# A change to a kernel

A Trainium2 kernel in raw Bass. Each change is traced through the code before it is run; then its result is given, and at the end why.

## The inputs

From the reference program:

~~~python
D_MODEL = 2048
BATCH = 1
SEQ = 256
DEPTH = 1
MIX_WIDTH = D_MODEL
DA_WIDTH = MIX_WIDTH // 2
RW_WIDTH = MIX_WIDTH - DA_WIDTH
DA_HEADS = 8
DA_V_DIM = DA_WIDTH // DA_HEADS
DA_QK_DIM = DA_V_DIM // 2
RW_HEAD_SIZE = 64
RW_HEADS = RW_WIDTH // RW_HEAD_SIZE
RW_DECAY_LORA = 64
RW_A_LORA = 64
RW_GATE_LORA = 160
IN_COLS = 3 * DA_WIDTH + 3 * RW_WIDTH
Q_BLOCK = 128
N_GROUPS = 4
EXPERTS_PER_GROUP = 8
N_EXPERTS = N_GROUPS * EXPERTS_PER_GROUP
TOP_K_IN_GROUP = 2
D_EXPERT = 512
MOE_BLOCK = 128
NORM_EPS = 1e-6
LN_X_EPS = 64e-5
kernel_name = 'hybrid_diffattn_rwkv7_hmoe'
_drawn_inputs = setup_inputs
def setup_inputs(seed: int = 0) -> dict:
    key = jax.random.key(seed)
    keys = iter(jax.random.split(key, 48))
    def nrm(shape, scale):
        return scale * jax.random.normal(next(keys), shape, jnp.float32)
    def uni(shape, lo, hi):
        return jax.random.uniform(next(keys), shape, jnp.float32, lo, hi)
    L, D = DEPTH, D_MODEL
    return {
        'x': nrm((BATCH, SEQ, D), 1.0),
        'g_mix': 1.0 + nrm((L, D), 0.02),
        'w_in': nrm((L, D, IN_COLS), D ** -0.5),
        'w_out': nrm((L, MIX_WIDTH, D), MIX_WIDTH ** -0.5),
        'da_lambda_q1': nrm((L, DA_QK_DIM), 0.1),
        'da_lambda_k1': nrm((L, DA_QK_DIM), 0.1),
        'da_lambda_q2': nrm((L, DA_QK_DIM), 0.1),
        'da_lambda_k2': nrm((L, DA_QK_DIM), 0.1),
        'da_subln_g': 1.0 + nrm((L, DA_V_DIM), 0.02),
        'rw_mu_x': uni((L, 3, D), 0.0, 1.0),
        'rw_mu_rkv': uni((L, 3, RW_WIDTH), 0.0, 1.0),
        'rw_w0': uni((L, RW_WIDTH), -2.5, 0.5),
        'rw_w1': nrm((L, D, RW_DECAY_LORA), D ** -0.5),
        'rw_w2': nrm((L, RW_DECAY_LORA, RW_WIDTH), 0.3 * RW_DECAY_LORA ** -0.5),
        'rw_a0': nrm((L, RW_WIDTH), 0.1),
        'rw_a1': nrm((L, D, RW_A_LORA), D ** -0.5),
        'rw_a2': nrm((L, RW_A_LORA, RW_WIDTH), 0.5 * RW_A_LORA ** -0.5),
        'rw_g1': nrm((L, D, RW_GATE_LORA), D ** -0.5),
        'rw_g2': nrm((L, RW_GATE_LORA, RW_WIDTH), RW_GATE_LORA ** -0.5),
        'rw_k_k': 0.85 + nrm((L, RW_WIDTH), 0.02),
        'rw_k_a': 1.0 + nrm((L, RW_WIDTH), 0.02),
        'rw_r_k': nrm((L, RW_HEADS, RW_HEAD_SIZE), 0.1),
        'rw_ln_w': 1.0 + nrm((L, RW_WIDTH), 0.02),
        'rw_ln_b': nrm((L, RW_WIDTH), 0.01),
        'g_ffn': 1.0 + nrm((L, D), 0.02),
        'moe_w_group': nrm((L, D, N_GROUPS), D ** -0.5),
        'moe_b_group': nrm((L, N_GROUPS), 0.01),
        'moe_w_expert': nrm((L, D, N_EXPERTS), D ** -0.5),
        'moe_b_expert': nrm((L, N_GROUPS, EXPERTS_PER_GROUP), 0.01),
        'moe_w_gate': nrm((L, N_EXPERTS, D, D_EXPERT), D ** -0.5),
        'moe_w_up': nrm((L, N_EXPERTS, D, D_EXPERT), D ** -0.5),
        'moe_w_down': nrm((L, N_EXPERTS, D_EXPERT, D), D_EXPERT ** -0.5),
        'g_final': 1.0 + nrm((D,), 0.02),
    }
def setup_inputs(seed=0):
    import zlib
    import numpy as np
    out = dict(_drawn_inputs(seed))
    spreads = {}
    factors = {'rw_k_k': 29.907,
     'rw_k_a': 3.26,
     'rw_ln_w': 4.867,
     'rw_ln_b': 17.551,
     'moe_b_group': 24.093,
     'moe_b_expert': 15.145,
     'g_final': 7.539,
     'da_lambda_k1': 4.476,
     'da_lambda_q2': 4.53,
     'da_subln_g': 8.0,
     'g_ffn': 3.457}
    for name, (base, spread) in spreads.items():
        noise = np.random.default_rng([zlib.crc32(name.encode()), seed]).standard_normal(out[name].shape)
        drawn = base * np.exp(spread * noise) if base else spread * noise
        out[name] = __import__('jax').numpy.asarray(drawn.astype(out[name].dtype))
    for name, factor in factors.items():
        out[name] = (out[name] * factor).astype(out[name].dtype)
    return out
~~~

## The kernel

This version passes the check below. Parts that the changes do not touch are left out, as marked.

~~~python
import math
from contextlib import ExitStack
import concourse.bass as bass
from concourse import mybir
ALU = mybir.AluOpType
ACT = mybir.ActivationFunctionType
AX = mybir.AxisListType
F32 = mybir.dt.float32
I32 = mybir.dt.int32
P = 128
S = 256
D = 2048
TT = S // P
L = 64
NC = S // L
KT = D // P
CW = 512
MW = D // 2
MT = MW // P
# ... lines 20 to 23 left out
B = 32
# ... lines 25 to 32 left out
        self.eng, self.sem, self.start, self.base, self.n = eng, sem, 0, 0, 0
    def mark(self, ins):
        ins.then_inc(self.sem, 1)
        self.n += 1
    def join(self):
        self.eng.wait_ge(self.sem, self.base + self.n)
# ... lines 39 to 44 left out
def one(p):
    return slice(p, p + 1) if isinstance(p, int) else bass.ds(p, 1)
def bcast(ap, n):
    return ap.unsqueeze(2).broadcast_to([ap.shape[0], ap.shape[1], n])
def hybrid_layer(nc, x, g_mix, w_in, w_out, da_lambda_q1, da_lambda_k1, da_lambda_q2, da_lambda_k2, da_subln_g,
# ... lines 50 to 52 left out
    with ExitStack() as ctx:
        def sb(name, shape, dt=F32):
            return ctx.enter_context(nc.sbuf_tensor(name, shape, dt))
        def sem(name):
            return ctx.enter_context(nc.semaphore(name))
        ps = ctx.enter_context(nc.psum_tensor("ps", [P, 8, CW], F32))
        ring = sb("ring", [P, MSLOTS * MSLOT])
        res = sb("res", [P, TT, D])
        xT = sb("xT", [P, KT, S])[:, :, :]
        oT = sb("oT", [P, KT, S])[:, :, :]
        wk = sb("wk", [P, 5376])
        ident = sb("ident", [P, P])
        same16 = sb("same16", [P, P])
        same32 = sb("same32", [P, P])
        same64 = sb("same64", [P, P])
        cross64 = sb("cross64", [P, P])
        causal = sb("causal", [P, 2, P])
        mask2 = sb("mask2", [P, 2, L])
# ... lines 71 to 76 stand in the diff
            n = 1
            for k in shape:
                n *= k
            v = ring[:, off:off + n]
# ... lines 81 to 83 left out
        def work(off, *shape):
            n = 1
            for k in shape:
                n *= k
            v = wk[:, off:off + n]
            if len(shape) == 2:
                v = v.rearrange("p (a b) -> p a b", a=shape[0])
            if len(shape) == 3:
                v = v.rearrange("p (a b c) -> p a b c", a=shape[0], b=shape[1])
            return v, off + n
# ... lines 94 to 98 left out
        lw, o = area(o, MT, S)
        asig, o = area(o, MT, S)
        gate, o = area(o, MT, S)
        otok, o = area(o, TT * MT, P)
        mixB, _ = area(o, KT, S)
# ... lines 104 to 106 left out
        mixA = oT
        diff, _ = area(ESLOTS * ESLOT + 2 * 3 * MT * S, KT, S)
        w1s, q = area(attn_area, KT, 64)
        a1s, q = area(q, KT, 64)
        g1s, q = area(q, KT, 160)
        w2s = otok.rearrange("p a b -> p (a b)")[0:64, 0:MW]
        a2s = otok.rearrange("p a b -> p (a b)")[64:128, 0:MW]
        g2a, q = work(0, MW)
        g2b, q = work(q, MW)
# ... lines 116 to 121 stand in the diff
        before = otok.rearrange("p a b -> p (a b)")[:, MW:MW + 4 * S].rearrange("p (a b) -> p a b", a=4)
        V_GMIX, V_MUX, V_MU, V_W0, V_A0 = 0, 16, 64, 88, 96
        V_KK, V_KA, V_RK, V_LNW, V_LNB, V_SUB = 104, 112, 120, 128, 136, 144
        NA_ROWS, NB_ROWS = 104, 41
        def col(c, n=1):
            return vec[:, c:c + n]
# ... lines 128 to 153 left out
        Gs = sb("Gs", [P, S])
        Gp = sb("Gp", [P, S])
        E2 = sb("E2", [P, S])
        spread = lw.rearrange("p a b -> p (a b)")[0:2 * MT, 0:MT * P]
# ... lines 158 to 177 left out
        eps6 = small[:, 6:7]
        epsln = small[:, 7:8]
        ss = small[:, 8:10]
        rs = small[:, 10:12]
# ... lines 182 to 185 left out
        rs2 = small[:, 28:30]
        osq, q = work(q, P)
        s_const = sem("constants_made")
        s_mask = sem("masks_made")
        s_x = [sem(f"x_tile_landed_{t}") for t in range(TT)]
# ... lines 191 to 193 left out
        s_ring = [sem(f"early_slot_landed_{s}") for s in range(ESLOTS)]
        s_free = sem("early_slots_read")
        v_own = sem("vector_own")
# ... lines 197 to 202 stand in the diff
        s_xT = sem("xT_ready")
        s_xTa = sem("xT_ready_by_scalar")
        s_pr = sem("rkv_block_projected")
        s_prA = sem("rkv_block_copied")
        s_mix = sem("lora_input_mixed")
        s_l1 = sem("lora_in_done")
        s_la = sem("lora_middle_ready")
        s_l2 = sem("lora_out_done")
        s_l3 = sem("lora_out_read")
# ... lines 212 to 292 left out
        G4 = P // B
        xe, q = place(0, 2, KT, B)
        xg, q = place(q, CW)
        partg, q = place(q, DE)
        silu, q = place(q, FT, B)
        hT, q = place(q, FT, B)
# ... lines 299 to 302 left out
        assert q <= KT * S
        gvec = oTf[:, KT * S - D:KT * S]
        yo, q = work(0, G4, CW)
        wr, _ = work(0, KT, NG + NE)
        wland, q0 = work(4764, KT * (NG + NE))
# ... lines 308 to 317 left out
        oh1, q = work(q, TT, NE)
        oh2, q = work(q, TT, NE)
        eqs, q = work(q, TT, NE)
# ... lines 321 to 327 stand in the diff
        falls, q = work(q, NE)
        UNITS = (S * 2) // B - 1
        XB = S // B - 1
# ... lines 331 to 337 left out
        ssb, q = work(q, TT, D // CW)
# ... lines 339 to 407 left out
        RB = 3 * MW // CW
# ... lines 409 to 411 left out
        xn = oT.rearrange("p k s -> p (k s)").rearrange("p (t d) -> p t d", t=TT)
# ... lines 413 to 421 left out
        def _(sp):
            def load_rkv(n, first=False):
                for kq in range(4):
                    if not first:
                        sp.wait_ge(s_free, n * 4 + (kq - 3))
                    sp.dma_start(eslot[kq].rearrange("p (k n) -> p k n", k=KQ),
                                 w_in_t[:, kq * KQ:(kq + 1) * KQ, bass.ds(n * CW + RW0, CW)]).then_inc(s_ring[kq], 16)
            for t in range(TT):
                sp.dma_start(res[:, t, :], x[0, t * P:(t + 1) * P, :]).then_inc(s_x[t], 16)
# ... lines 431 to 434 left out
            sp.dma_start(w2s, rw_w2[0]).then_inc(s_lora2, 16)
            sp.dma_start(a2s, rw_a2[0]).then_inc(s_lora2, 16)
            sp.dma_start(g2a, rw_g2[0, 0:P, :]).then_inc(s_lora2, 16)
            sp.dma_start(g2b[0:32, :], rw_g2[0, P:P + 32, :]).then_inc(s_lora2, 16)
            with sp.Fori(1, RB) as n:
                load_rkv(n)
            with sp.Fori(0, MT) as p:
                for kq in range(4):
                    sp.wait_ge(s_free, p * 4 + (4 * RB + kq - 3))
                    sp.dma_start(eslot[kq][:, 0:KQ * QC].rearrange("p (k n) -> p k n", k=KQ),
                                 w_in_t[:, kq * KQ:(kq + 1) * KQ, bass.ds(p * QC, QC)]).then_inc(s_ring[kq], 16)
            def load_out(half, blocks, slots):
                for s in slots:
                    j = blocks[s // 2]
                    sp.wait_ge(s_free, WO + 8 * (1 - half) + 4 * (j // 2) + s - 3)
# ... lines 450 to 464 left out
            sp.dma_start(gvec, g_ffn.broadcast_to([P, D])).then_inc(m_gv, 16)
# ... lines 466 to 488 left out
            for n in range(MSLOTS + 7 * 4 * CHUNKS, NE * CHUNKS):
                sp.wait_ge(m_read, n - MSLOTS + 1)
                s = (n + LEAD) % MSLOTS
                load_chunk(s, slice(n // CHUNKS, n // CHUNKS + 1), n % CHUNKS, m_ring[s])
# ... lines 493 to 503 left out
            for n in range(2 * TT):
                sp.wait_ge(m_fo, n + 1)
                t, cols = n // 2, slice(n % 2 * D // 2, (n % 2 + 1) * D // 2)
                sp.dma_start(out[0, t * P:(t + 1) * P, cols], hg[:, t, cols]).then_inc(s_out, 16)
            sp.wait_ge(s_out, 16 * 2 * TT)
        @block.gpsimd
        def _(pool):
            g = nc.gpsimd
            own = Tally(pool, s_const)
            own.mark(g.memset(ident[:, :], 0.0))
# ... lines 514 to 516 left out
            g.memset(eps6, 1e-6).then_inc(s_mask, 1)
            g.memset(epsln, 64e-5).then_inc(s_mask, 1)
            own.join()
            own.mark(g.affine_select(out=ident[:, :], in_=ident[:, :], compare_op=ALU.not_equal, fill=1.0,
# ... lines 521 to 526 left out
                own.mark(g.affine_select(out=causal[:, j, :], in_=ones[:, :], compare_op=ALU.is_ge, fill=0.0,
                                         base=j - 1, pattern=[[1, P]], channel_multiplier=-1))
            own.join()
            for v, w in blocks:
# ... lines 531 to 536 stand in the diff
                                     same64[:, hi].unsqueeze(1).broadcast_to([P, 2, L]), ALU.mult))
            own.mark(g.tensor_tensor(cross64[:, :], same64[:, :], same32[:, :], ALU.subtract))
            own.mark(g.tensor_copy(headcol[:, 2 * MT - 2:2 * MT].unsqueeze(2), same64[:, :].rearrange("p (h c) -> p h c", h=2)[:, :, 0:1]))
            own.join()
            own.mark(g.tensor_tensor(same32[:, :], same32[:, :], same16[:, :], ALU.subtract))
# ... lines 542 to 552 stand in the diff
                if not first:
                    pool.wait_ge(r_tk, n * 2 - 1)
                g.tensor_copy(vst, projR[:, one(n + 2 * MT), :]).then_inc(r_vst, 1)
            def copy_factors(n, par):
# ... lines 557 to 577 left out
            def stage(h):
                for j, dst in enumerate((q1, k1, v1)):
                    g.tensor_copy(dst, projA[:, bass.ds(h + j * MT, 1), :]).then_inc(t_st, 1)
            stage(0)
            for m in range(MT):
                bonus = projR[:, 2 * MT + m, :]
                g.tensor_scalar(bonus, bonus, col(V_LNB + m), None, ALU.add).then_inc(s_bg, 1)
            pool.wait_ge(s_bg, MT)
            bonus = projR[:, 2 * MT:3 * MT, :]
            g.tensor_tensor(bonus, bonus, gate, ALU.mult).then_inc(s_bg, 1)
# ... lines 588 to 604 left out
            g.iota(iotai, pattern=[[0, G4], [1, B]], base=1, channel_multiplier=0).then_inc(m_io, 1)
# ... lines 606 to 608 left out
            g.tensor_copy(wr[:, :, 0:NG], wland[:, 0:KT * NG].rearrange("p (k n) -> p k n", k=KT)).then_inc(m_wr, 1)
            g.tensor_copy(wr[:, :, NG:NG + NE], wland[:, KT * NG:].rearrange("p (k n) -> p k n", k=KT)).then_inc(m_wr, 1)
        @block.tensor
        def _(pe):
            mm = pe.matmul
            pe.wait_ge(s_mask, 3)
# ... lines 615 to 629 stand in the diff
            pe.wait_ge(s_vec, 1)
            for k in (KT - 2, KT - 1):
# ... lines 632 to 652 stand in the diff
            pe.wait_ge(s_mix, KT * 2)
            for k in range(KT):
                mm(ps[0:64, 4, 0:S], w1s[:, k, :], mixA[:, k, :], start=(k == 0), stop=(k == KT - 1))
                last = mm(ps[64:128, 4, 0:S], a1s[:, k, :], mixB[:, k, :], start=(k == 0), stop=(k == KT - 1),
                          tile_position=(0, 64))
# ... lines 658 to 686 stand in the diff
                    pe.wait_ge(s_sq, m // 2 + 1)
                last = mm(ps[:, 4 + m // 2, (m % 2) * S:(m % 2 + 1) * S], same64[:, :], tmp[:, m, :], start=True, stop=True)
                if m % 2:
                    last.then_inc(s_nrm, 1)
            heads = [slice(0, L), slice(L, P)]
            def products(q, par):
                pe.wait_ge(r_prep, q + 1)
                for j in range(2):
                    for cc in range(2):
                        c = 2 * j + cc
                        for n, f in enumerate((Bts[par], Kts[par])):
                            for h, rows in enumerate(heads):
# ... lines 699 to 705 left out
            def each(lhs, rhs, width):
                for c in range(NC):
                    for h, rows in enumerate(heads):
                        last = mm(ps[rows, 2 * h, c * width:(c + 1) * width], lhs[rows, c, :], rhs(rows, c), start=True, stop=True)
                return last
            def inverse(q, n):
# ... lines 712 to 715 left out
                elif n < 4:
# ... lines 717 to 723 left out
                elif n in (4, 6):
# ... lines 725 to 796 left out
            def project(p, par, step):
                for i in (2 * step, 2 * step + 1):
                    c, kq, half = i // 8, i // 2 % 4, i % 2
                    if c == 0 and half == 0:
                        pe.wait_ge(s_ring[kq], p * 16 + (16 * RB + 16))
                    if kq == 0 and half == 0:
                        pe.wait_ge(s_paA, p * 3 + c + 2)
                        if c == 1:
                            pe.wait_ge(s_prA, 4 * RB + 4)
# ... lines 806 to 815 left out
            for i in range(16):
                c, kq = i // 4, i % 4
                if i == 4:
                    pe.wait_ge(s_prA, 4 * RB)
# ... lines 820 to 826 left out
                if c == 0:
                    pe.wait_ge(s_ring[kq], (RB - 1) * 16 + 16)
                if kq == 0:
                    if c < 2:
                        pe.wait_ge(s_nst, c + 3)
                    else:
                        pe.wait_ge(s_prA, 4 * RB + c - 1)
# ... lines 834 to 842 left out
            pe.wait_ge(s_prA, 4 * RB + 3)
# ... lines 844 to 930 left out
            def turn_block(n):
                pe.wait_ge(m_xh, n + 1)
                for c in range(4):
                    cols = xh[:, n % 2, n // 2 * CW:(n // 2 + 1) * CW].rearrange("p (q k) -> p k q", k=4)
# ... lines 935 to 961 left out
            def gather(n, b, u, picks=2):
                pe.wait_ge(m_s, b * 8 + (2 * u + picks))
                for t in range(TT):
                    for c in range(G4):
                        half = xh[:, t, c // 2 * (D // 2):(c // 2 + 1) * (D // 2)].rearrange("p (q k) -> p k q", k=8)
                        last = mm(ps[c * B:(c + 1) * B, 0, :], pick[:, t, u * B:(u + 1) * B],
                                  half[:, c % 2 * 4:c % 2 * 4 + 4, :], start=(t == 0), stop=(t == TT - 1),
                                  tile_position=(0, c * B))
                last.then_inc(m_g, 1)
            def turn_tokens(n):
                pe.wait_ge(m_xg, n + 1)
                for c in range(CW // P):
                    last = pe.transpose(ps[:, 0, c * P:(c + 1) * P], xg[:, c * P:(c + 1) * P], ident[:, :])
                last.then_inc(m_xt2, 1)
            def turn_picks(b, cols=slice(0, P)):
                pe.wait_ge(m_sg, b * 8 + 8)
                pe.wait_ge(m_add, b * 8 + 4)
                for t in range(TT):
                    last = pe.transpose(ps[cols, 4, t * P:(t + 1) * P], pickg[:, t, cols], ident[:, :])
                last.then_inc(m_gt, 1)
            def gate_up(s, par, j):
                w = mslot(s, 8, DE)
                for kq in range(2):
                    for c in range(G4):
                        k = 4 * kq + c
                        last = mm(ps[c * B:(c + 1) * B, 1 + j % 2, :], xe[:, par, 8 * (j // 2) + k, :], w[:, k, :],
                                  start=(j < 2 and kq == 0), stop=(j >= 2 and kq == 1), tile_position=(0, c * B))
                return last
            def fold(n):
                pe.wait_ge(m_ya, n + 1)
                pe.wait_ge(m_yv, n + 1)
# ... lines 993 to 999 stand in the diff
                w = mslot(s, 2, D)
                for f in range(2):
                    for c in range(G4):
                        last = mm(ps[c * B:(c + 1) * B, 3, :], hT[:, 2 * d + f, :], w[:, f, c * CW:(c + 1) * CW],
                                  start=(d == 0 and f == 0), stop=(d == 1 and f == 1), tile_position=(0, c * B))
                return last
            def scatter(b, t, rows=slice(0, P)):
# ... lines 1007 to 1009 left out
            def expert(i, u, last_one):
# ... lines 1011 to 1023 left out
                fold(n)
# ... lines 1025 to 1051 left out
            with pe.If(units > 0):
                with pe.Fori(0, UNITS) as u:
                    with pe.If(units > u):
                        n = u + NE
                        gather(n, u + NB, 0, picks=2 * G4)
                        turn_picks(u + NB, slice(0, B))
# ... lines 1058 to 1062 left out
                        fold(n)
# ... lines 1064 to 1069 left out
                        for t in range(TT):
                            scatter(u + NB, t, slice(0, B))
                    pe.sem_inc(m_turn, 1)
        @block.scalar
        def _(act):
            a = nc.scalar
            own = Tally(act, a_own)
            load_rows(act, rows_a, ((g_mix, KT), (rw_mu_x, 3 * KT), (rw_mu_rkv, 3 * MT), (rw_w0, MT), (rw_a0, MT)))
            act.sem_inc(s_prA, 4)
            act.sem_inc(s_paA, 3)
            act.wait_ge(s_mask, 2)
            own.mark(a.activation(small[:, 31:32], eps6, ACT.Sqrt))
# ... lines 1082 to 1090 stand in the diff
            act.dma_start(lamrow[:, 3, :], da_lambda_k2.broadcast_to([P, 64])).then_inc(s_lam, 16)
            act.wait_ge(s_vec, 1)
            for b in (1, 3, 5, 7):
                act.wait_ge(s_xt, b + 1)
                for k in (2 * b, 2 * b + 1):
                    a.activation(xT[:, k, :], ps[:, b, (k % 2) * S:(k % 2 + 1) * S], ACT.Copy,
                                 scale=col(V_GMIX + k)).then_inc(s_xTa, 1)
            def rkv_copies(n):
                for c in range(4):
# ... lines 1100 to 1103 left out
                    a.copy(projR[:, one(n * 4 + c), :], ps[:, c, 0:S]).then_inc(s_prA, 1)
# ... lines 1105 to 1108 left out
            act.wait_ge(s_l1, 1)
            a.activation(tta[0:64, :], ps[0:64, 4, 0:S], ACT.Tanh).then_inc(s_la, 1)
            a.copy(tta[64:128, :], ps[64:128, 4, 0:S]).then_inc(s_la, 1)
            rkv_copies(2)
# ... lines 1113 to 1131 stand in the diff
                a.activation(tmp[:, 2 * b:2 * b + 2, :], ps[:, 4 + b, :].rearrange("p (a b) -> p a b", a=2),
                             ACT.Sqrt).then_inc(s_nst, 1)
            second = slice(L, P)
            both = (slice(0, L), second)
            def exps(n):
                act.wait_ge(r_g, n + 1)
                a.activation(E2[:, :], Gs[:, :], ACT.Exp, scale=-1.0)
# ... lines 1139 to 1142 left out
            def power(q, n):
                act.wait_ge(r_sq, q * 4 + n + 1)
                width = (L, 2 * L, 2 * L)[n]
                a.copy(Wm[second, :, :], ps[second, 2, 0:NC * width].rearrange("p (c t) -> p c t", c=NC)[:, :, 0:L]).then_inc(r_sqa, 1)
            def merge(q, j):
                act.wait_ge(r_m, q * 2 + j + 1)
                for h, rows in enumerate(both):
                    last = a.copy(Mm[rows, :, :], chunks(ps[rows, 2 * h, 0:S]))
                last.then_inc(r_ma, 1)
            def token_vb(q, par):
                act.wait_ge(r_tk, q * 2 + 1)
                for h, rows in enumerate(both):
                    last = a.copy(tokss[par][rows, 0:2, :, :].rearrange("p a c i -> p (a c i)"), ps[rows, 2 * h, :])
                last.then_inc(r_tka, 1)
            def token_k(q, par):
                act.wait_ge(r_tk, q * 2 + 2)
                for h, rows in enumerate(both):
                    last = a.copy(tokss[par][rows, 2, :, :].rearrange("p c i -> p (c i)"), ps[rows, 4 + h, S:2 * S])
                last.then_inc(r_tka, 1)
            def last_block_copy(c):
# ... lines 1163 to 1166 left out
                a.copy(projR[:, (RB - 1) * 4 + c, :], ps[:, 6 + c % 2, 0:S]).then_inc(s_prA, 1)
# ... lines 1168 to 1184 left out
            def solve_copy(p, par, k):
# ... lines 1186 to 1188 left out
                if phase < 2:
                    a.copy((Rs, SA)[phase][second, :], at).then_inc(r_sw, 1)
                else:
                    a.activation(Hs[(c + 1) % 2][second, :], at, ACT.Copy, scale=hscs[par][second, c:c + 1]).then_inc(r_sw, 1)
            def qkv_copy(p, par, c):
# ... lines 1194 to 1197 left out
                a.copy(projA[:, one(p * 3 + c), :], ps[:, 6 + (par + c) % 2, 0:S]).then_inc(s_paA, 1)
            def pair(p, par, more=True, prep=True):
# ... lines 1200 to 1219 left out
                a.copy(oT[second, one(p + MT), :], ps[second, 3, 0:S]).then_inc(r_yw, 1)
# ... lines 1221 to 1223 left out
            for b in range(4):
                act.wait_ge(s_cen, b + 1)
                a.activation(tmp[:, 2 * b:2 * b + 2, :], oT[:, MT + 2 * b:MT + 2 * b + 2, :], ACT.Square).then_inc(s_csq, 1)
# ... lines 1227 to 1230 left out
            a.activation(Gs[0:2 * MT, :], ps[0:2 * MT, 4, 0:S], ACT.Sqrt, bias=epsln[0:2 * MT, :],
                         scale=1.0 / 64).then_inc(s_gsd, 1)
            act.sem_inc(t_osq, 1)
            act.sem_inc(s_uov, 2)
            with act.Fori(0, MT) as h:
                act.wait_ge(t_vt, h + 1)
                a.copy(vtok.rearrange("p a b -> p (a b)"), ps[:, 2, 0:S]).then_inc(t_vta, 1)
                act.wait_ge(t_mx, h + 1)
                for t, cs in enumerate((slice(0, P), slice(P, 3 * P))):
                    for c in range(2):
                        last = a.activation(pw[:, c, cs], sc[:, c, cs], ACT.Exp, bias=mx[:, 2 * t + c:2 * t + c + 1],
                                            scale=0.125, accum_out=ssm[:, 2 * t + c:2 * t + c + 1])
                last.then_inc(t_p, 1)
                act.wait_ge(t_at, h + 1)
                a.copy(aT.rearrange("p a b -> p (a b)"), ps[:, 3, 0:3 * P]).then_inc(t_ata, 1)
                act.wait_ge(t_ov, h + 1)
                for t in range(TT):
                    act.wait_ge(t_osq, h * 2 + (t + 1))
                    a.activation(osq, otok[:, bass.ds(h + t * MT, 1), :], ACT.Square,
                                 accum_out=ssq[:, bass.ds(h + t * MT, 1)]).then_inc(t_osq, 1)
            act.wait_ge(t_osq, 2 * MT + 1)
            a.activation(rst, ssq, ACT.Sqrt, bias=eps6, scale=1.0 / P).then_inc(s_sst, 1)
            for b in (1, 3):
                act.wait_ge(s_ot, b + 1)
                a.activation(oT[:, 2 * b:2 * b + 2, :].rearrange("p a b -> p (a b)"), ps[:, b, :], ACT.Copy,
                             scale=subg).then_inc(s_oT, 1)
# ... lines 1257 to 1260 left out
            for n in range(2 * D // CW):
# ... lines 1262 to 1264 left out
                a.activation(scratch, res[:, t, j * CW:(j + 1) * CW], ACT.Square,
                             accum_out=ssb[:, t, j:j + 1]).then_inc(m_ss, 1)
                act.wait_ge(m_xt, n + 1)
                a.copy(xtr[:, n % 2, :, :].rearrange("p a b -> p (a b)"), ps[:, n % 4, :]).then_inc(m_xa, 1)
            squares = xh
            act.wait_ge(m_sm, 1)
            a.activation(rs, ss, ACT.Sqrt, bias=eps6, scale=1.0 / D).then_inc(m_sd, 1)
# ... lines 1272 to 1275 left out
            def tokens(n):
                act.wait_ge(m_g, n + 1)
                a.copy(xg, ps[:, 0, :]).then_inc(m_xg, 1)
# ... lines 1279 to 1282 left out
            def turned_picks(b, rows=slice(0, P)):
                act.wait_ge(m_gt, b + 1)
                a.copy(pickT[rows, :, :].rearrange("p a b -> p (a b)"), ps[rows, 4, 0:S]).then_inc(m_gtc, 1)
# ... lines 1286 to 1296 left out
            def outputs(n, u):
                act.wait_ge(m_read, n * CHUNKS + CHUNKS)
                a.copy(yo[u * B:(u + 1) * B, 0, :], ps[0:B, 3, :])
                a.copy(yo[u * B:(u + 1) * B, 1, :], ps[B:2 * B, 3, :]).then_inc(m_ya, 1)
# ... lines 1301 to 1318 left out
            act.dma_start(gfin, g_final.rearrange("(a d) -> a d", a=1).broadcast_to([P, D])).then_inc(m_gf, 16)
            act.wait_ge(m_tab, 1)
            units = act.value_load(unit_i[0:1, UNITS:UNITS + 1], min_val=0, max_val=UNITS)
            with act.If(units > 0):
                with act.Fori(0, UNITS) as u:
                    with act.If(units > u):
                        n = u + NE
                        tokens(n)
                        turned_picks(u + NB, slice(0, B))
# ... lines 1328 to 1332 left out
            own.mark(a.activation(small[:, 31:32], eps6, ACT.Sqrt))
            for t in range(TT):
                act.wait_ge(m_fin, 1)
                a.activation(squares[:, t, :], res[:, t, :], ACT.Square, accum_out=ss[:, t:t + 1]).then_inc(m_fs, 1)
                act.wait_ge(m_fs, t + 1)
                a.activation(rs[:, t:t + 1], ss[:, t:t + 1], ACT.Sqrt, bias=eps6, scale=1.0 / D).then_inc(m_fd, 1)
        @block.vector
# ... lines 1340 to 1350 stand in the diff
            own.mark(v.tensor_scalar(omka, col(V_KA, MT), -1.0, 1.0, ALU.mult, ALU.add))
            own.mark(v.tensor_scalar(subg, col(V_SUB), 1.0 - LAM0, None, ALU.mult))
            for b in (0, 2, 4, 6):
                dve.wait_ge(s_xt, b + 1)
                for k in (2 * b, 2 * b + 1):
                    v.tensor_scalar(xT[:, k, :], ps[:, b, (k % 2) * S:(k % 2 + 1) * S], col(V_GMIX + k), None,
                                    ALU.mult).then_inc(s_xT, 1)
            dve.wait_ge(s_xT, 8)
            dve.wait_ge(s_xTa, 8)
# ... lines 1360 to 1362 left out
            for j, mix in enumerate((mixA, mixB, mixA)):
                if j == 2:
                    dve.wait_ge(s_l1, 1)
                for k in range(KT):
                    v.scalar_tensor_tensor(mix[:, k, :], diff[:, k, :], col(V_MUX + j * KT + k), xT[:, k, :],
                                           ALU.mult, ALU.add).then_inc(s_mix, 1)
            dve.wait_ge(s_lam, 64)
            for j in range(2):
                v.tensor_tensor_reduce(out=lamrow[:, 2 * j, :], in0=lamrow[:, 2 * j, :], in1=lamrow[:, 2 * j + 1, :],
                                       scale=1.0, scalar=0.0, op0=ALU.mult, op1=ALU.add,
                                       accum_out=ldot[:, j:j + 1]).then_inc(s_ld, 1)
# ... lines 1374 to 1377 left out
            def mix_block(n):
                dve.wait_ge(s_prA, 4 * n + 8)
                src = projR[:, 4 * n:4 * n + 4, :]
                own.join()
                own.mark(v.tensor_tensor(before[:, :, 1:S], src[:, :, 0:S - 1], src[:, :, 1:S], ALU.subtract))
                own.mark(v.tensor_scalar(before[:, :, 0:1], src[:, :, 0:1], -1.0, None, ALU.mult))
                own.join()
                for m in range(4):
                    own.mark(v.scalar_tensor_tensor(src[:, m, :], before[:, m, :], col(V_MU + 4 * n + m), src[:, m, :],
# ... lines 1387 to 1396 left out
            dve.wait_ge(s_l3, 3 * MT)
# ... lines 1398 to 1408 left out
            def mix_last(m):
                dve.wait_ge(s_prA, 4 * RB + m + 1)
                src = projR[:, 4 * (RB - 1) + m, :]
# ... lines 1412 to 1599 left out
            for h in range(MT):
# ... lines 1601 to 1615 left out
                for t, cs in enumerate((slice(0, P), slice(P, 3 * P))):
# ... lines 1617 to 1633 left out
            add_rwkv_tile(MT - 1)
            for b in (0, 2):
                dve.wait_ge(s_ot, b + 1)
                v.tensor_scalar(oT[:, 2 * b:2 * b + 2, :].rearrange("p a b -> p (a b)"), ps[:, b, :], subg, None,
# ... lines 1638 to 1648 stand in the diff
                    dve.wait_ge(s_uo, 4 + j + 1)
                else:
                    dve.wait_ge(s_free, WO + 8 + 2 * j + 2)
                at = res[:, t, j * CW:(j + 1) * CW]
# ... lines 1653 to 1670 left out
            dve.wait_ge(m_ss, 2 * D // CW + 1)
            v.tensor_reduce(ss, ssb, AX.X, ALU.add).then_inc(m_sm, 1)
            dve.wait_ge(m_sd, 1)
            own.mark(v.reciprocal(rs2, rs))
# ... lines 1675 to 1677 left out
            for t in range(TT):
                own.mark(v.scalar_tensor_tensor(lg[:, t, :], ps[:, 6 + t, 0:NG + NE], rs2[:, t:t + 1], br, ALU.mult,
# ... lines 1680 to 1698 left out
            def pick_tokens(e0):
                for u in range(G4):
                    for t in range(TT):
                        v.tensor_scalar(pick[:, t, u * B:(u + 1) * B], iota4[:, 0:B], slot[:, t, one(e0 + u)],
                                        rs2[:, t:t + 1], ALU.is_equal, ALU.mult).then_inc(m_s, 1)
# ... lines 1704 to 1712 left out
            def outputs(n, u):
                dve.wait_ge(m_read, n * CHUNKS + CHUNKS)
                v.tensor_copy(yo[u * B:(u + 1) * B, 2, :], ps[2 * B:3 * B, 3, :])
                v.tensor_copy(yo[u * B:(u + 1) * B, 3, :], ps[3 * B:4 * B, 3, :]).then_inc(m_yv, 1)
# ... lines 1717 to 1797 left out
            for t in range(TT):
                v.tensor_tensor(hg[:, t, :], res[:, t, :], gfin, ALU.mult).then_inc(m_hg, 1)
# ... lines 1800 to 1803 left out
                for half in range(2):
                    at = hg[:, t, half * D // 2:(half + 1) * D // 2]
                    v.tensor_scalar(at, at, rs2[:, t:t + 1], None, ALU.mult).then_inc(m_fo, 1)
# ... lines 1807 to 1829 left out
~~~

## The check

Each version is built for the chip and then run in the instruction-level simulator with its race detector on. The run must end, and the outputs must be finite and agree with the reference within bounds. A version can fail by a data race, a semaphore race, a deadlock, NaN or inf, wrong values, a read of memory that it has not written, or a refusal by the build. The simulator fills memory that was never written with NaN and refuses most reads of bytes that still belong to an earlier tile.

## Change 1, to the kernel above

~~~diff
--- before.py
+++ after.py
@@ -71,6 +71,8 @@
         again = sb("again", [P, S])
         ones = sb("ones", [P, P])
         headcol = sb("headcol", [P, 2 * (2 * MT) - 2])
+        fold32 = sb("fold32", [P, 32])
+        ssv = sb("ssv", [P, 2 * TT])
         vec = sb("vec", [P, 161])
         small = sb("small", [P, 48])
         def area(off, *shape):
@@ -116,6 +118,7 @@
         tta, q = work(q, S)
         tga, q = work(q, S)
         tgb, q = work(q, S)
+        tgp, q = work(q, S)
         rows_a, q = work(q, P)
         rows_b, q = work(q, P)
         lamrow, q = work(q, 4, 64)
@@ -197,6 +200,7 @@
         a_own = sem("scalar_own")
         s_vecT = sem("vector_rows_turned")
         s_vec = sem("vectors_ready")
+        s_hsq = sem("x_half_squares_ready")
         s_std = sem("x_std_ready")
         s_xn = sem("xn_ready")
         s_xt = sem("xn_turned")
@@ -321,7 +325,6 @@
         mk, q = work(q, TT, NE)
         gk, q = work(q, TT, NE)
         slot, q = work(q, TT, NE)
-        folds, q = work(q, 2 * B)
         iota4, q = work(q, P)
         iotai, _ = work(q, P)
         iotai = iotai.bitcast(I32)
@@ -531,6 +534,7 @@
                 own.mark(g.affine_select(out=v, in_=v, compare_op=ALU.is_ge, fill=0.0, base=w - 1,
                                          pattern=[[w, P // w], [0, w]], channel_multiplier=-1))
             own.join()
+            g.tensor_tensor(fold32[:, :], ident[:, 0:32], ident[:, 32:64], ALU.add).then_inc(s_mask, 1)
             lo, hi = slice(0, L), slice(L, P)
             own.mark(g.tensor_tensor(mask2[:, :, :], causal[:, :, lo], same64[:, lo].unsqueeze(1).broadcast_to([P, 2, L]), ALU.mult))
             own.mark(g.tensor_tensor(again[:, 0:P].rearrange("p (a b) -> p a b", a=2), causal[:, :, hi],
@@ -542,11 +546,14 @@
             own.mark(g.tensor_tensor(mask2[:, :, :], mask2[:, :, :], again[:, 0:P].rearrange("p (a b) -> p a b", a=2), ALU.add))
             own.mark(g.tensor_tensor(cross64[:, lo], cross64[:, lo], cross64[:, hi], ALU.add))
             own.join()
+            own.mark(g.tensor_tensor(fold32[:, :], fold32[:, :], ident[:, 64:96], ALU.add))
             own.mark(g.memset(again[:, :], 1.0))
             own.mark(g.tensor_tensor(same16[:, lo], same16[:, lo], same16[:, hi], ALU.add))
             own.mark(g.tensor_tensor(same32[:, lo], same32[:, lo], same32[:, hi], ALU.add))
             own.join()
             own.mark(g.memset(again[:, :].rearrange("p (c t) -> p c t", t=L)[:, :, 0:1], 0.0))
+            own.mark(g.tensor_tensor(fold32[:, :], fold32[:, :], ident[:, 96:128], ALU.add))
+            own.join()
             g.tensor_tensor(same16[:, hi], ident[:, lo], ident[:, hi], ALU.add).then_inc(s_mask, 1)
             def stage_v(n, first=False):
                 pool.wait_ge(r_prep, n + 1)
@@ -615,15 +622,17 @@
             def turn(k, t):
                 return pe.transpose(ps[:, k // 2, (k % 2) * S + t * P:(k % 2) * S + (t + 1) * P],
                                     xn[:, t, k * P:(k + 1) * P], ident[:, :])
-            pe.wait_ge(s_xn, 1)
             for k in range(KT - 2):
+                if k % 8 == 0:
+                    pe.wait_ge(s_xn, k // 8 + 1)
                 turn(k, 0)
             pe.wait_ge(s_rows, 16 * ROW_LOADS)
             pe.transpose(vec_ps[:, 0:NA_ROWS], rows_a[0:NA_ROWS, :], ident[0:NA_ROWS, 0:NA_ROWS])
             pe.transpose(vec_ps[:, NA_ROWS:NA_ROWS + NB_ROWS], rows_b[0:NB_ROWS, :],
                          ident[0:NB_ROWS, 0:NB_ROWS]).then_inc(s_vecT, 1)
-            pe.wait_ge(s_xn, TT)
             for k in range(KT - 2):
+                if k % 8 == 0:
+                    pe.wait_ge(s_xn, k // 8 + 3)
                 last = turn(k, 1)
                 if k % 2:
                     last.then_inc(s_xt, 1)
@@ -632,21 +641,26 @@
                 for t in range(TT):
                     last = turn(k, t)
             last.then_inc(s_xt, 1)
-            def rkv_block(n):
+            def rkv_block(n, fold=False, outs=False):
                 for kq in range(4):
-                    pe.wait_ge(s_xT, 2 * max(kq, 1) + 2)
-                    pe.wait_ge(s_xTa, 2 * max(kq, 1) + 2)
+                    pe.wait_ge(s_xT, 2 * kq + 2)
+                    pe.wait_ge(s_xTa, 2 * kq + 2)
                     pe.wait_ge(s_ring[kq], n * 16 + 16)
                     wv = eslot[kq].rearrange("p (k n) -> p k n", k=KQ)
                     for c in range(4):
                         if kq == 0:
                             pe.wait_ge(s_prA, n * 4 + c + 1)
+                        if kq == 0 and outs:
+                            pe.wait_ge(s_l3, 2 * MT + MT // 2 + c + 1)
                         for k in range(KQ):
                             last = mm(ps[:, c, 0:S], wv[:, k, c * P:(c + 1) * P], xT[:, kq * KQ + k, :],
                                       start=(kq == 0 and k == 0), stop=(kq == 3 and k == KQ - 1))
                         if kq == 3 and c < 3:
                             last.then_inc(s_pr, 1)
                     last.then_inc(s_free, 1)
+                    if fold and kq == 0:
+                        pe.wait_ge(s_la, 4)
+                        mm(ps[0:32, 6, 0:S], fold32[:, :], tgp, start=True, stop=True).then_inc(s_l1, 1)
             with pe.Fori(0, 2) as n:
                 rkv_block(n)
             pe.wait_ge(s_lora1, 16 * 3)
@@ -658,29 +672,35 @@
             last.then_inc(s_l1, 1)
             rkv_block(2)
             pe.wait_ge(s_mix, KT * 3)
-            for c, (a, b) in enumerate(((0, 128), (128, 160))):
-                for k in range(KT):
-                    last = mm(ps[0:b - a, 5 + c, 0:S], g1s[:, k, a:b], mixA[:, k, :], start=(k == 0), stop=(k == KT - 1))
-                last.then_inc(s_l1, 1)
-            rkv_block(3)
+            for k in range(KT):
+                last = mm(ps[:, 5, 0:S], g1s[:, k, 0:128], mixA[:, k, :], start=(k == 0), stop=(k == KT - 1))
+            last.then_inc(s_l1, 1)
+            for kq in range(4):
+                for c in range(4):
+                    last = mm(ps[c * 32:(c + 1) * 32, 6, 0:S], g1s[:, 4 * kq + c, 128:160], mixA[:, 4 * kq + c, :],
+                              start=(kq == 0), stop=(kq == 3), tile_position=(0, c * 32))
+            last.then_inc(s_l1, 1)
+            rkv_block(3, fold=True)
             pe.wait_ge(s_lora2, 16 * 4)
-            pe.wait_ge(s_la, 4)
-            n = 0
-            for m in range(MT):
-                cols = slice(m * P, (m + 1) * P)
-                for j in range(3):
-                    bank = 4 + n % 4
-                    if n >= 4:
-                        pe.wait_ge(s_l3, n - 3)
-                    if j == 2:
-                        mm(ps[:, bank, 0:S], g2a[:, cols], tga[:, :], start=True, stop=False)
-                        last = mm(ps[:, bank, 0:S], g2b[0:32, cols], tgb[0:32, :], start=False, stop=True)
-                    else:
-                        rows = (slice(0, 64), slice(64, 128))[j]
-                        last = mm(ps[:, bank, 0:S], (w2s, a2s)[j][:, cols], tta[rows, :], start=True, stop=True)
-                    last.then_inc(s_l2, 1)
-                    n += 1
-            rkv_block(4)
+            pe.wait_ge(s_la, 5)
+            for half in range(2):
+                for i in range(MT):
+                    m, j, bank = 4 * half + i // 2, i % 2, (4 + i) % 8 if half == 0 else i
+                    if half == 1:
+                        pe.wait_ge(s_l3, i + 5)
+                    elif i >= 4:
+                        pe.wait_ge(s_prA, 4 * 4 + i - 3)
+                    rows = (slice(0, 64), slice(64, 128))[j]
+                    mm(ps[:, bank, 0:S], (w2s, a2s)[j][:, m * P:(m + 1) * P], tta[rows, :], start=True,
+                       stop=True).then_inc(s_l2, 1)
+                for i in range(4):
+                    m, bank = 4 * half + i, 4 * (1 - half) + i
+                    pe.wait_ge(s_l3, 12 * half + (i + 1))
+                    mm(ps[:, bank, 0:S], g2a[:, m * P:(m + 1) * P], tga[:, :], start=True, stop=False)
+                for i in range(4):
+                    m, bank = 4 * half + i, 4 * (1 - half) + i
+                    mm(ps[:, bank, 0:S], g2b[0:32, m * P:(m + 1) * P], tgb[0:32, :], start=False, stop=True).then_inc(s_l2, 1)
+            rkv_block(4, outs=True)
             pe.wait_ge(s_l3, 3 * MT)
             for m in range(MT):
                 if m % 2 == 0:
@@ -993,7 +1013,7 @@
                 for c, part in enumerate((partg, partu)):
                     pe.wait_ge(m_p, n * 2 + c + 1)
                     for f in range(FT):
-                        last = mm(ps[:, 3, (2 * f + c) * B:(2 * f + c + 1) * B], part[:, f * P:(f + 1) * P], folds[:, 0:B],
+                        last = mm(ps[:, 3, (2 * f + c) * B:(2 * f + c + 1) * B], part[:, f * P:(f + 1) * P], fold32[:, :],
                                   start=True, stop=True)
                 last.then_inc(m_sel, 1)
             def down(s, d):
@@ -1082,9 +1102,11 @@
             junk = mixB.rearrange("p (t a) b -> p t (a b)", t=TT)
             for t in range(TT):
                 act.wait_ge(s_x[t], 16)
-                own.mark(a.activation(junk[:, t, :], res[:, t, :], ACT.Square, accum_out=ss[:, t:t + 1]))
-                own.join()
-                a.activation(rs[:, t:t + 1], ss[:, t:t + 1], ACT.Sqrt, bias=eps6, scale=1.0 / D).then_inc(s_std, 1)
+                own.mark(a.activation(junk[:, t, 0:D // 2], res[:, t, 0:D // 2], ACT.Square, accum_out=ss[:, t:t + 1]))
+                own.join()
+                act.wait_ge(s_hsq, t + 1)
+                a.activation(rs[:, t:t + 1], ss[:, t:t + 1], ACT.Sqrt, bias=ssv[:, TT + t:TT + t + 1],
+                             scale=1.0 / D).then_inc(s_std, 1)
             act.dma_start(lamrow[:, 0, :], da_lambda_q1.broadcast_to([P, 64])).then_inc(s_lam, 16)
             act.dma_start(lamrow[:, 1, :], da_lambda_k1.broadcast_to([P, 64])).then_inc(s_lam, 16)
             act.dma_start(lamrow[:, 2, :], da_lambda_q2.broadcast_to([P, 64])).then_inc(s_lam, 16)
@@ -1113,19 +1135,19 @@
             act.wait_ge(s_l1, 2)
             a.activation(tga, ps[:, 5, 0:S], ACT.Sigmoid).then_inc(s_la, 1)
             act.wait_ge(s_l1, 3)
+            a.copy(tgp, ps[:, 6, 0:S]).then_inc(s_la, 1)
+            act.wait_ge(s_l1, 4)
             a.activation(tgb[0:32, :], ps[0:32, 6, 0:S], ACT.Sigmoid).then_inc(s_la, 1)
             rkv_copies(3)
-            n = 0
-            for m in range(MT):
-                for j in range(3):
-                    act.wait_ge(s_l2, n + 1)
-                    src = ps[:, 4 + n % 4, 0:S]
-                    if j == 2:
-                        a.copy(gate[:, m, :], src).then_inc(s_l3, 1)
-                    else:
-                        a.activation((lw, asig)[j][:, m, :], src, ACT.Sigmoid,
-                                     bias=col((V_W0, V_A0)[j] + m)).then_inc(s_l3, 1)
-                    n += 1
+            for half in range(2):
+                for i in range(MT):
+                    m, j, bank = 4 * half + i // 2, i % 2, (4 + i) % 8 if half == 0 else i
+                    act.wait_ge(s_l2, 12 * half + (i + 1))
+                    a.activation((lw, asig)[j][:, m, :], ps[:, bank, 0:S], ACT.Sigmoid,
+                                 bias=col((V_W0, V_A0)[j] + m)).then_inc(s_l3, 1)
+                for i in range(4):
+                    act.wait_ge(s_l2, 12 * half + (MT + i + 1))
+                    a.copy(gate[:, 4 * half + i, :], ps[:, 4 * (1 - half) + i, 0:S]).then_inc(s_l3, 1)
             rkv_copies(4)
             for b in range(4):
                 act.wait_ge(s_nrm, b + 1)
@@ -1340,11 +1362,19 @@
         def _(dve):
             v = nc.vector
             own = Tally(dve, v_own)
+            lastk = mixB.rearrange("p (t a) b -> p t (a b)", t=TT)
             for t in range(TT):
+                dve.wait_ge(s_x[t], 16)
+                own.mark(v.tensor_tensor_reduce(out=lastk[:, t, D // 2:D], in0=res[:, t, D // 2:D], in1=res[:, t, D // 2:D],
+                                                scale=1.0, scalar=0.0, op0=ALU.mult, op1=ALU.add,
+                                                accum_out=ssv[:, t:t + 1]))
+                own.join()
+                v.tensor_scalar(ssv[:, TT + t:TT + t + 1], ssv[:, t:t + 1], 1.0 / D, 1e-6, ALU.mult, ALU.add).then_inc(s_hsq, 1)
                 dve.wait_ge(s_std, t + 1)
                 own.mark(v.reciprocal(rs2[:, t:t + 1], rs[:, t:t + 1]))
                 own.join()
-                v.tensor_scalar(xn[:, t, :], res[:, t, :], rs2[:, t:t + 1], None, ALU.mult).then_inc(s_xn, 1)
+                for half in (slice(0, D // 2), slice(D // 2, D)):
+                    v.tensor_scalar(xn[:, t, half], res[:, t, half], rs2[:, t:t + 1], None, ALU.mult).then_inc(s_xn, 1)
             dve.wait_ge(s_vecT, 1)
             v.tensor_copy(vec[:, 0:NA_ROWS + NB_ROWS], vec_ps).then_inc(s_vec, 1)
             dve.wait_ge(s_vec, 1)
@@ -1638,11 +1668,7 @@
                                 ALU.mult).then_inc(s_oT, 1)
             dve.wait_ge(m_io, 2)
             own.mark(v.tensor_scalar(falls, iota4[:, 0:NE], -1.0, float(NE + 1), ALU.mult, ALU.add))
-            quarters = ident[:, :].rearrange("p (a b c) -> p a b c", a=2, b=2)
-            own.mark(v.tensor_tensor(folds.rearrange("p (a c) -> p a c", a=2), quarters[:, :, 0, :], quarters[:, :, 1, :],
-                                     ALU.add))
-            own.join()
-            own.mark(v.tensor_tensor(folds[:, 0:B], folds[:, 0:B], folds[:, B:2 * B], ALU.add))
+            own.join()
             for n in range(2 * D // CW):
                 j, t = n // 2, n % 2
                 if t == 0:
~~~

### Trace

1. Hunks in order.
- New `fold32` [P,32] and `ssv` [P,4] in SBUF; new `tgp` in `wk`; new semaphore `s_hsq`; `folds` removed from `wk`.
- Pool: `fold32` built in three adds. The first increments `s_mask`; the other two are marked on `own`.
- PE: `s_xn` waits now count halves (1, 2, 3, 4).
- PE: `rkv_block` has new `s_xT`/`s_xTa` thresholds, an `outs` wait on `s_l3`, and a `fold` matmul into bank 6.
- PE: the second gate LoRA piece is split over four column tiles of bank 6. The LoRA outputs are reordered over banks 0-7 in two halves.
- PE: the MoE `fold` reads `fold32[:, :]`.
- ACT: squares over the first half of D, `bias=ssv[...]`, a copy into `tgp`, reordered output copies.
- DVE: squares of the other half, `xn` written in halves, `folds` construction removed.

2. Half squares. ACT sums `res[:, t, 0:1024]` into `ss`. DVE sums `1024:2048` into `ssv[:, t]`, joins, then writes `ssv*1/D + 1e-6` and increments `s_hsq`. ACT waits `s_hsq` at t+1, and its Sqrt computes ss/D + bias, which is the full mean plus eps. ACT needs DVE's `s_hsq` 1 and DVE then needs `s_std` 1, so there is no cycle. `junk` and `lastk` are disjoint halves of `mixB`. The bias is a [P,1] fp32 operand, which ScalarE accepts.

3. `s_xn`. DVE increments in the order t0 half 0, t0 half 1, t1 half 0, t1 half 1, giving 1..4. PE at t=0 waits 1 for k=0 and 2 for k=8. At t=1 it waits 3 for k=0 and 4 for k=8. Each half holds 8 k-tiles of 128, so the reads match. The last k=14,15 come after value 4.

4. `rkv_block`, first trip n=0. Old thresholds for kq=0..3: 4, 4, 6, 8. New ones: 2, 4, 6, 8. Does value 2 cover the operands? kq=0 reads `xT[:, 0..3, :]`. DVE handles b = 0, 2, 4, 6, so `s_xT`=2 means k=0,1. ACT handles b = 1, 3, 5, 7, so `s_xTa`=2 means k=2,3. The moving operand is covered.

5. Does it cover the destination? `turn` placed the transposed k-tiles at `ps[:, k // 2, ...]`, so bank 2 holds k=4,5 and bank 3 holds k=6,7. They are read by DVE (`b=2`, raising `s_xT` to 3 and 4) and by ACT (`b=3`, raising `s_xTa` to 3 and 4). In kq=0 the loop `for c in range(4)` issues `mm(ps[:, c, 0:S], ..., start=(kq == 0 and k == 0))` into banks 0, 1, 2 and 3.

For c=2 the waits passed are `s_xT`>=2, `s_xTa`>=2, `s_ring[0]`>=16 and `s_prA`>=3. `act.sem_inc(s_prA, 4)` preset `s_prA` at the start of ACT's block, so it carries nothing about the transposes. `s_vec` 1 precedes both readers. No wait therefore puts the c=2 matmul after DVE's reads of bank 2, nor the c=3 matmul after ACT's reads of bank 3. The old `max(kq, 1)` gave 4 and 4, which freed all four banks.

The matmul writes columns 0:256 of bank 2, the same bytes that the k=4 `tensor_scalar` reads. This is an unordered write against a read in one bank. The PSUM page of the Trainium skill says TensorE and VectorE or ScalarE on the same bank and quadrant at once raise an error, and that nothing arbitrates. Finding: a data race on banks 2 and 3.

6. Second place: `fold32`. On the printed lines `s_mask` goes eps6 -> 1, epsln -> 2, the first `fold32` add -> 3, `same16[:, hi]` -> 4. PE's only printed wait is `pe.wait_ge(s_mask, 3)`, formerly met by the last of these. It now passes after the first add, when ident is complete; that suffices for the transposes. Is the `fold32` matmul in `rkv_block(3, fold=True)` ordered after the adds of `ident[:, 64:96]` and `ident[:, 96:128]`? Those adds raise only Pool's own tally. PE waits `s_la` 4, raised by ACT, whose printed wait is `s_mask` 2. No printed line joins PE to the last add. An unchanged wait for 3 in an omitted line would also be met early. A second unordered pair follows from the printed lines. It is later, and is likely harmless in value because Pool finishes early. Within Pool the first add is unmarked, but later marked instructions are joined before the second add, on the same partitions and cores.

7. Gate fold values. Column tile c writes partitions 32c..32c+31 of bank 6, each with its own start over kq. `has_written` works per quadrant, so the four groups are independent. ACT copies all 128 rows to `tgp` as `s_la` 4. PE then writes `ps[0:32, 6]` and raises `s_l1` to 4, and ACT reads it. In block 3, kq=0 needs `s_prA` up to 16, which ACT's `rkv_copies(2)` supplies before the gate copies. There is no cycle.

8. LoRA outputs, half 0. i=0..3 use banks 4-7 after `s_la` 5. i=4..7 use banks 0-3 after `s_prA` 17..20, exactly block 3's copies. Gates 0-3 reuse banks 4-7 after `s_l3` 1..4. In half 1, i=0..7 use banks 0-7 after `s_l3` 5..12: banks 0-3 were read as 5..8 and banks 4-7 as 9..12. Gates use banks 0-3 after 13..16. `s_l2` runs 8 then 4 per half, matching ACT's `12*half` terms. Block 4 waits `s_l3` 21+c, the gate copies of banks 0-3 in half 1. All agree.

9. MoE `fold`. `fold32` is the sum of ident's four 32-column slices, as `folds[:, 0:B]` was. Its [P,32] operand is legal for PE. The full `wk` layout is partly left out, so no total is formed; dropping `folds` moves `iota4` and `iotai` down within `wk`.

10. Weighing. The bank 2 and bank 3 overwrite is met first, in `rkv_block(0)`, and rests wholly on printed lines. If the matmul wins, values also go wrong, but the missing order is what a race detector should report first. The `fold32` pair points the same way. Deadlock and build refusal find no support. The forecast is a data race between PE's writes to banks 2 and 3 and the reads that drain the transposes.

Verdict before the run: it fails with a data race (chance of passing: 4 in 100).

### Result

The version failed with a data race.

~~~text
PsumBankConflict: PSUM bank conflict (core 0): PE WRITE(ps) and the earlier DVE READ(ps) both use PSUM bank 2, partitions 0-31, and nothing orders them: the earlier instruction is DVE instruction #19 and engine PE is only synchronized with DVE instructions through #17.
Prior Instruction I-5785 : DVE TensorScalarPtr out=[dt.float32@xT_set+1280:[[4096, 128], [1, 256]]] in=[dt.float32@ps_set+1280:[[4096, 128], [1, 256]], dt.float32@vec_set+5:[[161, 128], [1, 1]]] op0=AluOpType.mult reverse0=False op1=AluOpType.bypass reverse1=False apply_transpose=False is_tensor_scalar_addr=False is_scalar_tensor_tensor=False is_tensor_tensor_scan=False negate_second_output=False  update:S[xT_ready]++1
Current Instruction I-733 :  PE Matmult wait:S[rkv_block_copied]>=R[PE_tmp_730] out=[dt.float32@ps_set+1024:[[4096, 128], [1, 256]]] in=[dt.float32@xT_set:[[4096, 128], [1, 256]], dt.float32@ring_set+256:[[32768, 128], [1, 128]]] start_tensor_calc=True stop_tensor_calc=False tile_size=(128, 128) tile_position=(0, 0) 
~~~

## Trying a fix

Step 5 found this fault: the PE Matmult at ps offset 1024 is c=2 of kq=0, and DVE #19 at ps offset 1280 is the k=5 read, also bank 2. A repair needs counts 4 and 4 before c=2, leaving c=0 and 1 early; step 6's pair needs `s_mask` 4.

~~~diff
--- before.py
+++ after.py
@@ -651,4 +651,7 @@
                         if kq == 0:
                             pe.wait_ge(s_prA, n * 4 + c + 1)
+                        if kq == 0 and c == 2:
+                            pe.wait_ge(s_xT, 4)
+                            pe.wait_ge(s_xTa, 4)
                         if kq == 0 and outs:
                             pe.wait_ge(s_l3, 2 * MT + MT // 2 + c + 1)
@@ -660,4 +663,5 @@
                     last.then_inc(s_free, 1)
                     if fold and kq == 0:
+                        pe.wait_ge(s_mask, 4)
                         pe.wait_ge(s_la, 4)
                         mm(ps[0:32, 6, 0:S], fold32[:, :], tgp, start=True, stop=True).then_inc(s_l1, 1)
~~~

Counts 4 and 4 place the c=2 and c=3 matmuls after every read of banks 2 and 3, while counts 2 and 2 still free banks 0 and 1. DVE and ACT reach 4 without block 0. `s_mask` 4 follows Pool's joined `fold32` adds and orders later mask readers through `s_l1`. Both counts are always reached. The remaining risk lies in left-out readers of masks and in faults past the first stop; the printed counts agree, so passing is likely. Chance of passing: 88 in 100.

The patched version passed the check.

The run confirms both hunks together, not the `s_mask` hunk alone; the patched version was not run on a chip. The bank waits cure the fault but order slightly more than needed. "A repair needs counts 4 and 4 before c=2" is too strong: c=2 writes bank 2 and needs only `s_xT` 4, so `s_xTa` 4 could move to c=3. That overlap is given up. Mask readers in left-out lines cannot be traced from the printed code; for them only the passing run speaks.

## Why change 1 failed

The waits passed before a matmul have to cover, together, the banks it writes as well as the operands it reads. Before the change `max(kq, 1)` did both: 4 and 4 at kq=0 meant banks 0 to 3 had been drained.

A chip would be exposed too. The Trainium skill's PSUM page says a TensorE write and a VectorE read on one bank and quadrant at the same time raise an error, even at disjoint columns, and nothing arbitrates. If the matmul wins at k=4, the tile is overwritten.

The trace in hindsight. Step 5 decided it: operand thresholds of 2 cover `xT`, not banks 2 and 3. It pictured the k=4 read on the same bytes. The message names the k=5 read, other columns of the same bank; both were unordered.

The recounts in step 8 hold: `s_prA` 17 to 20, `s_l3` 5 to 16 and 21+c.

Step 6's second pair is unordered on the printed lines, and the failing run stopped before reaching it. The patched version orders it: `pe.wait_ge(s_mask, 4)` is met only after the last `fold32` add is joined. No run shows whether the check would have reported that pair. Step 6's remark that Pool finishes early was a guess. Step 9 left the `wk` layout open; the patched version passed with it.

To carry over. When a wait is lowered to match only the operand that an instruction reads, check separately whether the old count also freed the memory that it writes. If it did, some wait must still order that write after the earlier reads, in PSUM bank by bank. Subtract any preset such as `sem_inc` from the counts.
